# A change to a kernel

A Trainium2 kernel in Tile. Each change is traced through the code before it is run; then its result is given, and at the end why.

## The inputs

From the reference program:

~~~python
D_MODEL = 2048
BATCH = 1
SEQ = 256
DEPTH = 1
N_MIXERS = 2
EXPAND = 2
BRANCH_WIDTH = EXPAND * D_MODEL
SC_WIDTH = 3
LRU_CONV_WIDTH = 4
LRU_HEAD_DIM = 256
LRU_HEADS = BRANCH_WIDTH // LRU_HEAD_DIM
RGLRU_C = 8.0
N_CONV_LAYERS = (DEPTH + 1) // N_MIXERS
N_LRU_LAYERS = DEPTH // N_MIXERS
EPS = 1e-6
kernel_name = "hybrid_shortconv_rglru_adaln"
_drawn_inputs = setup_inputs
def setup_inputs(seed: int = 0) -> dict:
    key = jax.random.key(seed)
    ks = jax.random.split(key, 24)
    D, E, H, Dh = D_MODEL, BRANCH_WIDTH, LRU_HEADS, LRU_HEAD_DIM
    nA, nB = N_CONV_LAYERS, N_LRU_LAYERS
    f32 = jnp.float32
    n = lambda k, shape, s: jax.random.normal(k, shape, f32) * s
    x = jax.random.normal(ks[0], (BATCH, SEQ, D), f32)
    c = jax.random.normal(ks[1], (BATCH, D), f32)
    norm_g = 1.0 + n(ks[2], (DEPTH, D), 0.02)
    ada_w = n(ks[3], (DEPTH, D, 3 * D), 0.5 * D ** -0.5)
    ada_b = n(ks[4], (DEPTH, 3 * D), 0.02)
    sc_w_in = n(ks[5], (nA, D, 4 * E), D ** -0.5)
    sc_conv_w = n(ks[6], (nA, SC_WIDTH, E), SC_WIDTH ** -0.5)
    sc_w_out = n(ks[7], (nA, E, D), E ** -0.5)
    lru_w_in = n(ks[8], (nB, D, 2 * E), D ** -0.5)
    lru_conv_w = n(ks[9], (nB, LRU_CONV_WIDTH, E), LRU_CONV_WIDTH ** -0.5)
    lru_conv_b = n(ks[10], (nB, E), 0.02)
    lru_w_a = n(ks[11], (nB, H, Dh, Dh), Dh ** -0.5)
    lru_b_a = n(ks[12], (nB, H, Dh), 0.02)
    lru_w_x = n(ks[13], (nB, H, Dh, Dh), Dh ** -0.5)
    lru_b_x = n(ks[14], (nB, H, Dh), 0.02)
    a_pow_c = jax.random.uniform(ks[15], (nB, E), f32, minval=0.9, maxval=0.999)
    a0 = a_pow_c ** (1.0 / RGLRU_C)
    lru_lambda = jnp.log(a0) - jnp.log1p(-a0)
    lru_w_out = n(ks[16], (nB, E, D), E ** -0.5)
    final_g = 1.0 + n(ks[17], (D,), 0.02)
    return {
        "x": x, "c": c, "norm_g": norm_g, "ada_w": ada_w, "ada_b": ada_b,
        "sc_w_in": sc_w_in, "sc_conv_w": sc_conv_w, "sc_w_out": sc_w_out,
        "lru_w_in": lru_w_in, "lru_conv_w": lru_conv_w, "lru_conv_b": lru_conv_b,
        "lru_w_a": lru_w_a, "lru_b_a": lru_b_a, "lru_w_x": lru_w_x, "lru_b_x": lru_b_x,
        "lru_lambda": lru_lambda, "lru_w_out": lru_w_out, "final_g": final_g,
    }
def setup_inputs(seed=0):
    import zlib
    import numpy as np
    out = dict(_drawn_inputs(seed))
    spreads = {}
    factors = {'norm_g': 5.944, 'ada_b': 2.767, 'final_g': 2.829}
    for name, (base, spread) in spreads.items():
        noise = np.random.default_rng([zlib.crc32(name.encode()), seed]).standard_normal(out[name].shape)
        drawn = base * np.exp(spread * noise) if base else spread * noise
        out[name] = __import__('jax').numpy.asarray(drawn.astype(out[name].dtype))
    for name, factor in factors.items():
        out[name] = (out[name] * factor).astype(out[name].dtype)
    return out
~~~

## The kernel

This version passes the check below.

~~~python
from contextlib import ExitStack, contextmanager
import concourse.bass as bass
import concourse.tile as tile
from concourse import mybir
from concourse._compat import with_exitstack
from concourse.masks import make_identity
F32 = mybir.dt.float32
F32R = mybir.dt.float32r
AF = mybir.ActivationFunctionType
ALU = mybir.AluOpType
P = 128
D = 2048
E = 4096
T = 256
KT = D // P
NCT = E // P
TT = T // P
EPS = 1e-6
CT = 4
NCH = 4
NS = CT * NCH
ADA = [2] * 8
QUARTERS = (1, 2, 3, 0)
SLOT = 2048
ASLOT = 1024
NSLOT = KT // CT + 4 * NCH
LOAD = 0.19
ALOAD = 1.55
PRODUCTS = 0.343
VBLOCK = 0.143
VPIECE = 1.5
VSUM = 1.22
SBLOCK = 0.119
SCOPY = 1.03
SSEED = 2.05
WLAG = 6.0
ALAG = 9.0
WAHEAD = 14.0
AAHEAD = 6.0
def plan():
    steps, ready = [], [0.0] * ADA[0]
    done = {}
    pieces = [(sum(ADA[:g]), nk, i) for g, nk in enumerate(ADA) if g for i in range(4 * nk)]
    load, pe, dve, act = 0.0, 4.0, 0.0, 0.0
    burst = SLOT // P
    def ada():
        nonlocal load, dve
        k0, nk, i = pieces.pop(0)
        steps.append(("ada", k0, nk, i))
        load = max(load, dve - AAHEAD) + ALOAD
        dve = max(dve, load + 2.0) + VPIECE
        if i == 4 * nk - 1:
            ready.extend([dve + ALAG] * nk)
    def products(n, need):
        nonlocal load, pe, dve, act
        load = max(load, pe - WAHEAD)
        pe = max(pe, need, load + min(n, burst) * LOAD + WLAG) + n * PRODUCTS
        load += n * LOAD
        act = max(act, load + 2.0) + n * SBLOCK
        dve = max(dve, load + 2.0) + n * VBLOCK
    def fill():
        while pieces and max(load, dve - AAHEAD) + ALOAD + burst * LOAD + WLAG < pe:
            ada()
    order = [(ch, q) for ch in range(NCH) for q in QUARTERS]
    new = list(order)
    while new or any(k < KT for k in done.values()):
        fill()
        hi = sum(r <= pe for r in ready)
        if new:
            p = new.pop(0)
            done[p] = 0
        else:
            old = [p for p in order if done[p] < KT]
            p = old[0] if hi == KT else min(old, key=lambda p: done[p])
            while hi == done[p]:
                while len(ready) == hi:
                    ada()
                pe = max(pe, ready[hi])
                hi = sum(r <= pe for r in ready)
        products((hi - done[p]) * CT, ready[hi - 1])
        seed = done[p] > 0 and act < dve
        if done[p] == 0:
            act += SCOPY
        elif seed:
            act += SSEED
        else:
            dve += VSUM
        steps.append(("mm", *p, done[p], hi, seed))
        done[p] = hi
    while pieces:
        ada()
    return steps
@with_exitstack
def short_conv_layer(ctx: ExitStack, tc: tile.TileContext, x, c, norm_g, ada_w, ada_b, w_in, conv_w, w_out, final_g, out):
    nc = tc.nc
    PSUM = bass.MemoryType.PSUM
    line = ctx.enter_context(tc.tile_pool(name="line", bufs=1, side="right"))
    line.tile([P, 56], F32, tag="line", name="line")
    const = ctx.enter_context(tc.tile_pool(name="const", bufs=1))
    const.tile([P, 48], F32, tag="line0", name="line0")
    adap = ctx.enter_context(tc.tile_pool(name="adap", bufs=2))
    adap.tile([P, 24], F32, tag="line1", name="line1", bufs=1)
    wpool = ctx.enter_context(tc.tile_pool(name="wpool", bufs=2))
    psum = ctx.enter_context(tc.tile_pool(name="psum", bufs=3, space=PSUM))
    hpool = ctx.enter_context(tc.tile_pool(name="hpool", bufs=1, side="right"))
    line2 = ctx.enter_context(tc.tile_pool(name="line2", bufs=1, side="right"))
    line2.tile([P, 48], F32, tag="line2", name="line2")
    slots = ctx.enter_context(tc.tile_pool(name="slots", bufs=NSLOT, side="right"))
    def slot(shape, name, dtype=F32):
        return slots.tile(shape, dtype, tag="slot", name=name)
    nth = {"raw": 0, "hi": 0, "lo": 0}
    fourth = {}
    def pad(n, name, pool=wpool):
        pool.tile([P, n], F32, tag=name, name=name, bufs=1)
    def w_tile(kind, name, dtype=F32, i=None):
        if i is None:
            size = 4 if kind in fourth else 3
            i = nth[kind] % size
            nth[kind] = i + 1
        if i == 3:
            return hpool.tile([P, SLOT + 64], dtype, tag=fourth[kind], name=name)[:, 16 : 16 + SLOT]
        return wpool.tile([P, SLOT], dtype, tag=f"{kind}{i}", name=name, bufs=1)
    pad(32, "line4")
    for i in range(3):
        w_tile("lo", "place", i=i)
    pad(32, "line3")
    for kind in ("hi", "raw"):
        for i in range(3):
            w_tile(kind, "place", i=i)
    def raw_tile(name):
        return w_tile("raw", name)
    after = mybir.DependencyInfo(mybir.DependencyClass.NoSync, mybir.DependencyReason.DATA)
    @contextmanager
    def in_order():
        traced = nc.cur_bb.bb.instructions
        n = len(traced)
        yield
        last = {}
        for ins in list(traced[n:]):
            if ins.engine in last:
                tc.add_manual_dep(ins, last[ins.engine], after, reason="in order")
            last[ins.engine] = ins.name
        ended.update(last)
    @contextmanager
    def behind(last):
        traced = nc.cur_bb.bb.instructions
        n = len(traced)
        yield
        for ins in list(traced[n:]):
            if ins.engine in last:
                tc.add_manual_dep(ins, last[ins.engine], after, reason="behind")
    lined_up = {}
    @contextmanager
    def of_kind(letter):
        traced = nc.cur_bb.bb.instructions
        n = len(traced)
        yield
        for ins in list(traced[n:]):
            lined_up.setdefault((ins.engine, letter), []).append(ins)
    def interleave(engine, letters):
        left = {k: iter(v) for (e, k), v in lined_up.items() if e == engine}
        front = None
        for letter in letters:
            ins = next(left[letter])
            if front is not None:
                tc.add_manual_dep(ins, front.name, after, reason="in the order of the letters")
            front = ins
    @contextmanager
    def later(n):
        now = tc.cur_priority
        tc.cur_priority = now + n
        yield
        tc.cur_priority = now
    def first_load(raw, k):
        col = QUARTERS[0] * E
        nc.sync.dma_start(raw[:, k * CT * P : (k + 1) * CT * P], w_in[0, k * P : (k + 1) * P, col : col + CT * P])
    ended = {}
    pinned = ctx.enter_context(ExitStack())
    pinned.enter_context(in_order())
    def rows_tile(name):
        return const.tile([96, P], F32, tag="rows", name=name)
    rows1 = rows_tile("rows1")
    HX = D // 2
    GIVE = 300
    LEAD = 80
    IDLE = (3, 5)
    ON_PE = (1, 11, 13, 15)
    xt = [[slot([P, HX], f"x{t}{dh}") for dh in range(2)] for t in range(TT)]
    nc.scalar.dma_start(rows1[64:80, :], c.rearrange("o (k p) -> (o k) p", p=P))
    for t in range(TT):
        for dh in range(2):
            nc.sync.dma_start(xt[t][dh], x[t * P : (t + 1) * P, dh * HX : (dh + 1) * HX])
    nc.scalar.dma_start(rows1[0:16, :], norm_g.rearrange("o (k p) -> (o k) p", p=P))
    nc.scalar.dma_start(rows1[16:64, :], ada_b.rearrange("o (k p) -> (o k) p", p=P))
    adas = ada_w[0].rearrange("(k p) (s f) -> p k s f", p=P, s=3)
    NK0 = ADA[0]
    first_ada = []
    for n, (j, kk) in enumerate(((0, 4), (4, 4), (8, 4), (12, 2), (14, 1), (15, 1))):
        at = w_tile(("lo", "hi")[n % 2], "at0")[:, : kk * 2 * NK0 * P]
        at = at.rearrange("p (k s f) -> p k s f", k=kk, s=2)
        for i in range(0, kk, 2):
            ks = slice(i, min(i + 2, kk))
            for s in range(2):
                nc.sync.dma_start(at[:, ks, s, :], adas[:, j : j + kk, s, 0 : NK0 * P][:, ks])
        first_ada.extend(at[:, i] for i in range(kk))
    raw0 = raw_tile("raw0")
    for k in range(NK0):
        first_load(raw0, k)
    ident = const.tile([P, P], F32, tag="ident", name="ident")
    make_identity(nc, ident)
    ones = const.tile([P, 1], F32, tag="ones", name="ones")
    nc.vector.memset(ones, 1.0)
    eps_t = const.tile([P, 1], F32, tag="eps", name="eps_t")
    nc.vector.memset(eps_t, EPS)
    vec = const.tile([P, 64], F32, tag="vec", name="vec")
    cw = const.tile([P, 96], F32, tag="cw", name="cw")
    silu_c = const.tile([P, KT], F32, tag="silu", name="silu_c")
    def turn(rows, lo, n, dst):
        tp = psum.tile([P, 512], F32, tag="sm", name="tp_v", bufs=2)[:, : n - lo]
        nc.tensor.transpose(tp, rows[lo:n, :], ident[lo:n, lo:n])
        if dst is not None:
            nc.vector.tensor_copy(dst, tp)
        return tp
    def idle(n):
        for _ in range(n):
            nc.tensor.matmul(tp_idle, ident, ones[:, 0:1].to_broadcast([P, 512]), start=True, stop=True)
    warm = const.tile([P, 1], F32, tag="warm", name="warm")
    tp_idle = psum.tile([P, 512], F32, tag="sm", name="tp_idle", bufs=2)
    silu = nc.scalar.activation(silu_c, turn(rows1, 64, 80, None), AF.Silu)
    root = nc.scalar.activation(warm, eps_t, AF.Sqrt)
    tc.add_manual_dep(root.ins, silu.ins.name, after, reason="one change of table")
    idle(IDLE[0])
    tp_v = turn(rows1, 0, 64, None)
    gT = vec[:, 0:KT]
    bias = vec[:, KT : 3 * KT].rearrange("p (s k) -> p s k", s=2)
    idle(IDLE[1])
    ssq = const.tile([P, 2, TT], F32, tag="ssq", name="ssq")
    rstd = const.tile([P, TT], F32, tag="rstd", name="rstd")
    junk = hpool.tile([P, TT, HX], F32, tag="b0", name="junk")
    for t in range(TT):
        for dh in range(2):
            if t == 0:
                sq = nc.scalar.activation(junk[:, t], xt[t][dh], AF.Square, accum_out=ssq[:, dh, t : t + 1])
                tc.add_manual_dep(sq.ins, root.ins.name, after, reason="one change of table")
            else:
                nc.vector.scalar_tensor_tensor(
                    out=junk[:, t], in0=xt[t][dh], scalar=1.0, in1=xt[t][dh], op0=ALU.mult, op1=ALU.mult,
                    accum_out=ssq[:, dh, t : t + 1],
                )
    nc.vector.tensor_copy(vec, tp_v)
    nc.vector.tensor_scalar_add(bias[:, 1], bias[:, 1], 1.0)
    nc.vector.tensor_tensor(out=rstd, in0=ssq[:, 0, :], in1=ssq[:, 1, :], op=ALU.add)
    nc.scalar.activation(rstd, rstd, AF.Sqrt, bias=eps_t, scale=1.0 / D)
    nc.vector.reciprocal(rstd, rstd)
    hT = [hpool.tile([P, SLOT + 64], F32R, tag=f"b{g}", name="hT") for g in range(3)]
    hT += [hpool.tile([P, 4 * T], F32R, tag=tag, name="hT") for tag in ("b3", "big2")]
    def tokens(k, part):
        g, i = (k // 4, k % 4) if k < 12 else (k // 2 - 3, k % 2)
        o = (2 * i + part) * T
        return hT[g][:, o : o + T]
    hh_ = [tokens(k, 0) for k in range(KT)]
    hl_ = [tokens(k, 1) for k in range(KT)]
    xs = [slot([P, CT, T], f"xs{j}") for j in range(KT // CT)]
    def turn_x(j):
        tp = psum.tile([P, CT, T], F32, tag="mm", name="tp_x")
        for i in range(CT):
            for t in range(TT):
                c0 = (j * CT + i) % 8 * P
                nc.tensor.transpose(tp[:, i, t * P : (t + 1) * P], xt[t][j // 2][:, c0 : c0 + P], ident)
        return tp
    def keep_x(j, tp):
        for i in range(CT):
            k = j * CT + i
            nc.scalar.activation(xs[j][:, i], tp[:, i], AF.Copy, scale=gT[:, k : k + 1])
    mod = const.tile([P, 2, KT], F32, tag="mod", name="mod")
    def add_biases(k0, nk, sums):
        ks = slice(k0, k0 + nk)
        sums = sums.rearrange("p (s k) -> p s k", s=2)
        nc.vector.tensor_tensor(out=mod[:, :, ks], in0=sums, in1=bias[:, :, ks], op=ALU.add)
    def high_tokens(k):
        hf = xs[k // CT][:, k % CT, :]
        nc.scalar.activation(hh_[k], hf, AF.Identity, bias=mod[:, 0, k : k + 1], scale=mod[:, 1, k : k + 1])
    def low_tokens(k):
        hf = xs[k // CT][:, k % CT, :]
        nc.vector.tensor_scalar(
            out=hf, in0=hf, scalar1=mod[:, 1, k : k + 1], scalar2=mod[:, 0, k : k + 1], op0=ALU.mult, op1=ALU.add
        )
        nc.vector.tensor_tensor(out=hl_[k], in0=hf, in1=hh_[k].bitcast(F32), op=ALU.subtract)
    def modulate(k0, nk, sums):
        with of_kind("m"):
            add_biases(k0, nk, sums)
        with of_kind("t"):
            for k in range(k0, k0 + nk):
                high_tokens(k)
                low_tokens(k)
    last_low = [None]
    def hi_tile():
        return w_tile("hi", "hi", F32R)
    def lo_tile(lo_tag="lo"):
        return w_tile(lo_tag, "lo", F32R)
    def split_hi(raw, n, hi=None):
        hi = hi_tile() if hi is None else hi
        nc.scalar.copy(hi[:, :n], raw[:, :n])
        return hi
    def split_lo(raw, n, hi, lo_tag="lo", lo=None):
        lo = lo_tile(lo_tag) if lo is None else lo
        last_low[0] = nc.vector.tensor_tensor(
            out=lo[:, :n], in0=raw[:, :n], in1=hi[:, :n].bitcast(F32), op=ALU.subtract
        )
        return hi, lo
    HALF = SLOT // 2
    other_half = [None]
    def places(n):
        if n <= HALF and other_half[0]:
            tiles, other_half[0] = other_half[0], None
            return [b[:, HALF:SLOT] for b in tiles]
        tiles = raw_tile("raw_s"), hi_tile(), lo_tile()
        other_half[0] = tiles if n <= HALF else None
        return tiles
    def split(raw, n, lo_tag="lo"):
        return split_lo(raw, n, split_hi(raw, n), lo_tag)
    sums0 = psum.tile([P, 512], F32, tag="sm", name="sum0", bufs=2)
    gv0 = adap.tile([P, 2, 2 * P], F32, tag="gv", name="gv0")[:, :, 0 : NK0 * P]
    for dh in range(2):
        for t in range(TT):
            nc.scalar.activation(xt[t][dh], xt[t][dh], AF.Copy, scale=rstd[:, t : t + 1])
    def sum0(k, rows, col, tiles=range(NK0)):
        for o in range(2 * NK0):
            if o % NK0 in tiles:
                nc.tensor.matmul(
                    sums0[:, o * P : (o + 1) * P], rows[:, o // NK0, (o % NK0) * P : (o % NK0 + 1) * P],
                    col.to_broadcast([P, P]),
                    start=k == ON_PE[0] and o == 0, stop=k is None, skip_group_check=True,
                )
    for k in range(KT):
        c_k = silu_c[:, k : k + 1]
        at, gv = first_ada[k], gv0
        if k in ON_PE:
            if k == 11:
                for j in range(3):
                    keep_x(j, turn_x(j))
                tp_3 = turn_x(3)
            sum0(k, at, c_k, (0,) if k == KT - 1 else range(NK0))
            if k < KT - 1:
                continue
            at, gv = at[:, :, P : NK0 * P], gv0[:, :, P : NK0 * P]
        if k == 0:
            nc.vector.tensor_scalar_mul(gv, at, c_k)
        else:
            nc.vector.scalar_tensor_tensor(out=gv, in0=at, scalar=c_k, in1=gv, op0=ALU.mult, op1=ALU.add)
    blocks0 = [raw0[:, k * CT * P : (k + 1) * CT * P] for k in range(NK0)]
    hi0 = []
    def first_bias(k):
        sum0(None, gv0, ones[:, 0:1], (k,))
        both = sums0.rearrange("p (s k f) -> p s k f", s=2, k=NK0)[:, :, k, 0]
        nc.vector.tensor_tensor(out=mod[:, :, k], in0=both, in1=bias[:, :, k], op=ALU.add)
    def first_tokens(k, out):
        nc.scalar.activation(out, xs[0][:, k, :], AF.Identity, bias=mod[:, 0, k : k + 1], scale=mod[:, 1, k : k + 1])
    pieces0 = []
    first_bias(0)
    nc.vector.tensor_scalar(
        out=hh_[0], in0=xs[0][:, 0, :], scalar1=mod[:, 1, 0:1], scalar2=mod[:, 0, 0:1], op0=ALU.mult, op1=ALU.add
    )
    for k in range(NK0):
        hi0.append(split_hi(blocks0[k], CT * P))
        if k:
            first_tokens(k, hh_[k])
        first_tokens(k, xs[0][:, k, :])
        pieces0.append(split_lo(blocks0[k], CT * P, hi0[k]))
        if k + 1 < NK0:
            first_bias(k + 1)
        nc.vector.tensor_tensor(out=hl_[k], in0=xs[0][:, k, :], in1=hh_[k].bitcast(F32), op=ALU.subtract)
    pinned.close()
    def conv(ct, u, cv):
        nc.scalar.activation(u, cv, AF.Copy, scale=cw[:, 64 + ct : 65 + ct])
        nc.vector.scalar_tensor_tensor(
            out=u[:, 1:T], in0=cv[:, 0 : T - 1], scalar=cw[:, 32 + ct : 33 + ct], in1=u[:, 1:T], op0=ALU.mult, op1=ALU.add
        )
        nc.vector.scalar_tensor_tensor(
            out=u[:, 2:T], in0=cv[:, 0 : T - 2], scalar=cw[:, ct : ct + 1], in1=u[:, 2:T], op0=ALU.mult, op1=ALU.add
        )
    def split_y(dst, y):
        nc.scalar.copy(dst[:, :, 0, :], y)
        nc.vector.tensor_tensor(out=dst[:, :, 1, :], in0=y, in1=dst[:, :, 0, :].bitcast(F32), op=ALU.subtract)
    FOLD = 8
    TURNS = (1064, 1300, 1556, 1850)
    acc = {}
    sums = {}
    turns = []
    def ada_piece(k0, nk, piece):
        w = nk * P
        kk = ASLOT // (2 * w)
        if piece == 0:
            sums[k0] = adap.tile([P, 2, 2 * P], F32, tag="gv", name="gv")
        gv = sums[k0][:, :, 0:w]
        j = piece * kk
        at = adap.tile([P, ASLOT], F32, tag="at", name="at", bufs=4)
        at4 = at.rearrange("p (k s f) -> p k s f", k=kk, s=2)
        with of_kind("a"):
            for s in range(2):
                nc.sync.dma_start(at4[:, :, s, :], adas[:, j : j + kk, s, k0 * P : k0 * P + w])
        with later(GIVE), of_kind("s"):
            ada_sums(j, kk, at4, gv)
        if j + kk == KT:
            with later(-LEAD):
                ada_done(k0, nk, gv)
    def ada_sums(j, kk, at4, gv):
        for i in range(kk):
            c_k = silu_c[:, j + i : j + i + 1]
            if j + i == 0:
                with behind(ended):
                    nc.vector.tensor_scalar_mul(gv, at4[:, i], c_k)
            else:
                nc.vector.scalar_tensor_tensor(out=gv, in0=at4[:, i], scalar=c_k, in1=gv, op0=ALU.mult, op1=ALU.add)
    def ada_done(k0, nk, gv):
        tp = psum.tile([P, 4, P], F32, tag="sm", name="tp_g", bufs=2)
        gs = const.tile([P, 4], F32, tag="gs", name="gs", bufs=2)
        if k0 >= FOLD:
            h = P // 2
            nc.gpsimd.dma_start(gv[0:h, 0], gv[h:P, 0], accum_op=ALU.add)
            nc.gpsimd.dma_start(gv[h:P, 1], gv[0:h, 1], accum_op=ALU.add)
            nc.gpsimd.tensor_copy(gv[h:P, 0], gv[h:P, 1])
            turns.append([nc.tensor.transpose(tp[:, k, :], gv[:, 0, k * P : (k + 1) * P], ident) for k in range(nk)])
            halves = tp[:, 0:nk, :].rearrange("p k (s f) -> p s k f", s=2)
        else:
            for o in range(2 * nk):
                nc.tensor.transpose(tp[:, o, :], gv[:, o // nk, (o % nk) * P : (o % nk + 1) * P], ident)
            halves = tp[:, 0 : 2 * nk, :].rearrange("p (s k) f -> p s k f", s=2)
        with of_kind("r"):
            nc.vector.reduce_sum(
                gs[:, 0 : 2 * nk].rearrange("p (s k) -> p s k", s=2), halves, axis=mybir.AxisListType.X
            )
        modulate(k0, nk, gs[:, 0 : 2 * nk])
    opener = [None]
    products = []
    def product(dst, hi, lo, k, i, begins, left, ends):
        w, h = ((hi, hh_), (hi, hl_), (lo, hh_))[i]
        mm = last_mm[0] = nc.tensor.matmul(dst, w, h[k], start=begins and left, stop=ends, skip_group_check=True)
        products.append(mm)
        if begins and left:
            opener[0] = mm
        elif begins:
            tc.add_manual_dep(mm.ins, opener[0].ins.name, after, reason="the bank's flags are cleared first")
    def chunk_products(bank, hi, lo, o0, k, k0, k1, seed=False, late=False, parts=(0, 1, 2)):
        begins = k == k0 and not seed
        terms = [(m, i) for i in (0, 2, 1) for m in range(CT)] if late else [(m, i) for m in range(CT) for i in parts]
        for m, i in terms:
            o = slice(o0 + m * P, o0 + (m + 1) * P)
            product(bank[:, m, :], hi[:, o], lo[:, o], k, i, begins and i == 0, m % 2 == 0, 2 in parts and k == k1 - 1 and (m, i) == terms[-1])
    last_mm = [None]
    def keep(ch, q, k0, bank, seed=False):
        if k0 == 0 or seed:
            if k0 == 0:
                acc[ch, q] = slot([P, CT, T], f"acc{ch}{q}")
            with of_kind("k"):
                nc.scalar.copy(acc[ch, q], bank)
        else:
            with of_kind("v"):
                nc.vector.tensor_tensor(out=acc[ch, q], in0=bank, in1=acc[ch, q], op=ALU.add)
    def part(ch, q, k0, k1, seed):
        col = q * E + ch * CT * P
        step = SLOT // (CT * P)
        first = k0
        bank = psum.tile([P, CT, T], F32, tag="mm", name="mm_s")
        if seed:
            with of_kind("e"):
                nc.scalar.copy(bank, acc[ch, q])
        if pieces0:
            for k in range(NK0):
                chunk_products(bank, *pieces0[k], 0, k, k0, k1, late=True)
            pieces0.clear()
            k0 = NK0
        for s0 in range(k0, k1, step):
            sk = min(step, k1 - s0)
            n = sk * CT * P
            raw, hi, lo = places(n)
            with of_kind("w"):
                nc.sync.dma_start(
                    raw[:, :n].rearrange("p (k f) -> p k f", k=sk),
                    w_in[0, s0 * P : (s0 + sk) * P, col : col + CT * P].rearrange("(k p) f -> p k f", p=P),
                )
            at = len(acc) if k0 == 0 else KT
            with behind(ended if at < 3 else {}):
                with of_kind("h"):
                    halves = 2 if at == 1 else 1
                    for i in range(0, n, n // halves):
                        o = slice(i, i + n // halves)
                        split_hi(raw[:, o], n // halves, hi[:, o])
                with of_kind("l"):
                    split_lo(raw, n, hi, lo=lo)
            for i0 in range(0, sk, 2):
                for parts in ((0, 1), (2,)) if at < KT else ((0, 1, 2),):
                    for i in range(i0, min(i0 + 2, sk)):
                        chunk_products(bank, hi, lo, i * CT * P, s0 + i, k0, k1, seed, parts=parts)
        if len(acc) == 1:
            with behind(ended), of_kind("x"):
                keep_x(3, tp_3)
        keep(ch, q, first, bank, seed)
    ys = []
    def mixed(ch):
        for h in range(0, CT, 2):
            cq, vq, gq, bq = (acc[ch, q][:, h : h + 2, :] for q in QUARTERS)
            nc.vector.tensor_tensor(out=cq, in0=cq, in1=vq, op=ALU.mult)
            nc.scalar.activation(gq, gq, AF.Silu)
            for j in range(2):
                conv(ch * CT + h + j, vq[:, j, :], cq[:, j, :])
            nc.vector.tensor_tensor(out=gq, in0=gq, in1=bq, op=ALU.mult)
            nc.vector.tensor_tensor(out=vq, in0=vq, in1=gq, op=ALU.mult)
            ys.append(slot([P, 2, 2, T], f"y{len(ys)}", F32R))
            split_y(ys[-1], vq)
    LATER = (10, 14)
    whole = [0] * NCH
    for kind, *step in plan():
        if kind == "ada":
            ada_piece(*step)
        else:
            ch, k1 = step[0], step[3]
            part(*step)
            if step[2] == 0 and len(acc) in LATER:
                with tc.issue_after(last_mm[0].ins), behind(ended):
                    if len(acc) == LATER[0]:
                        rows2 = rows_tile("rows2")
                        nc.gpsimd.dma_start(rows2[:, :], conv_w.rearrange("w (k p) -> (w k) p", p=P))
                    else:
                        with of_kind("c"):
                            turn(rows2, 0, 96, cw)
            whole[ch] += k1 == KT
            if k1 == KT and whole[ch] == 4:
                mixed(ch)
    for turned_rows, n in zip(turns, TURNS):
        tc.add_manual_dep(turned_rows[0].ins, products[n].ins.name, after, reason="the folded sums are there")
        tc.add_manual_dep(products[n + 1].ins, turned_rows[-1].ins.name, after, reason="no later")
    for mm, prior in zip(products[TURNS[0] - 96 : TURNS[-1] + 192], products[TURNS[0] - 97 :]):
        tc.add_manual_dep(mm.ins, prior.ins.name, after, reason="in written order")
    interleave(mybir.EngineType.SP, (
        "wwaawaawaawaawwwaaaawwaaaawwaawaawaaaawaawwaawwaaaaaawwaawaaaaaawaawaawaaaawaawaawaaaawaawaawaawaaaa"
        "aawwaaaawaaaawwaaaawaawaaaawwaaaawaawaaaawaawaawaaaawaawaawaa"
    ))
    interleave(nc.vector.engine, (
        "lslsslslsslssllsslssllsssslslsrmslsttttslscsssslllssllssssssvlrmssltttstslssssslsslsslssssrlsmlsttst"
        "tslslsssssslslssslsssslslrmtststtsslslsssslslsssslssrlmssslttstsstlsslsssslsslsslrmssssttlttsslssls"
    ))
    interleave(nc.scalar.engine, (
        "hhhkxxxxhkhkkhkhhkhkhhkkhkhkhttkkhkhehhkhhkekehehkttekhekehkehkehkehkehttkhehkehhkhehkhettkehhkehhke"
        "hhkehtthkehhkehhkttehhkhehkhehhketthhkehhkehhkeh"
    ))
    ys.extend(slot([P, 2, 2, T], f"y{j}", F32R) for j in range(len(ys), NCT // 2))
    gate_slots = [slot([P, 2, 4, P], f"gate{j}", F32R) for j in range(2)]
    zs = [slot([P, 2, 2, T], f"z{j}") for j in range(2)]
    dram = ctx.enter_context(tc.tile_pool(name="dram", bufs=1, space=bass.MemoryType.DRAM))
    gate_row = dram.tile([1, D], F32, tag="gate_row", name="gate_row")
    nc.gpsimd.dma_start(gate_row, ada_b[0:1, 2 * D : 3 * D])
    def gate_columns(c0, n):
        if c0 < D // 2:
            return closing[0][:, D // 2 + c0 : D // 2 + c0 + n]
        flat = gate_slots[0].rearrange("p h s f -> p (h s f)").bitcast(F32)
        return flat[:, c0 % 1024 : c0 % 1024 + n]
    def gate(dc):
        return gate_columns(dc * 512, 512)
    gate_todo = [(dc, j) for dc in range(4) for j in range(0, KT, 2)]
    gacc = [None]
    turned = zs[0][:, 0].rearrange("p a f -> p (a f)")
    def gate_piece():
        if not gate_todo:
            return
        dc, j = gate_todo.pop(0)
        at = adap.tile([P, ASLOT], F32, tag="at", name="at_g", bufs=4)
        at3 = at.rearrange("p (k f) -> p k f", k=2)
        with later(GIVE):
            gate_sums(dc, j, at3)
    def gate_sums(dc, j, at3):
        nc.sync.dma_start(at3, adas[:, j : j + 2, 2, dc * 512 : (dc + 1) * 512])
        if j == 0:
            gacc[0] = adap.tile([P, 512], F32, tag="gv", name="gacc")
        ga = gacc[0]
        for i in range(2):
            s = silu_c[:, j + i : j + i + 1]
            if j + i == 0:
                nc.vector.tensor_scalar_mul(ga, at3[:, i, :], s)
            else:
                nc.vector.scalar_tensor_tensor(out=ga, in0=at3[:, i, :], scalar=s, in1=ga, op0=ALU.mult, op1=ALU.add)
        if j + 2 == KT:
            away = 64
            while away:
                nc.gpsimd.dma_start(turned[0 : P - away], ga[away:P])
                nc.gpsimd.dma_start(turned[P - away : P], ga[0:away])
                nc.gpsimd.tensor_tensor(out=ga, in0=ga, in1=turned, op=ALU.add)
                away //= 2
            nc.gpsimd.dma_start(gate_row[0:1, dc * 512 : (dc + 1) * 512], ga[0:1], accum_op=ALU.add)
    KP = 8
    EP = 4
    W = 512
    SEVEN = range(8, 16)
    SEVEN_2 = range(10, 16)
    forms = {}
    ended_silu = [None]
    def token_forms(pair, u):
        sums = zs[0][:, 1].rearrange("p a (b f) -> p (a b) f", f=P)
        a11, a12 = u[:, 0, 0:P], u[:, 1, 0:P]
        a21, a22 = u[:, 0, P:T], u[:, 1, P:T]
        s1n, s2, s3, s4 = (sums[:, j] for j in range(4))
        nc.vector.scalar_tensor_tensor(out=s1n, in0=a21, scalar=-1.0, in1=a22, op0=ALU.mult, op1=ALU.subtract)
        nc.vector.scalar_tensor_tensor(out=s2, in0=s1n, scalar=-1.0, in1=a11, op0=ALU.mult, op1=ALU.subtract)
        nc.vector.tensor_tensor(out=s3, in0=a11, in1=a21, op=ALU.subtract)
        nc.vector.tensor_tensor(out=s4, in0=a12, in1=s2, op=ALU.subtract)
        if pair < 10:
            form = gate_slots[pair - 8]
            hi, lo = form[:, 0], form[:, 1]
        elif pair < 14:
            form = adap.tile([P, ASLOT], F32R, tag="at", name="form", bufs=4).rearrange("p (h s f) -> p h s f", h=2, f=P)
            hi, lo = form[:, 0], form[:, 1]
        elif pair == 14:
            hi, lo = (adap.tile([P, 512], F32R, tag="gv", name="form_g").rearrange("p (s f) -> p s f", f=P) for _ in range(2))
        else:
            form = hpool.tile([P, 2, 4, P], F32R, tag="big2", name="form_h")
            hi, lo = form[:, 0], form[:, 1]
        forms[pair] = hi, lo
        nc.scalar.copy(hi, sums)
        nc.vector.tensor_tensor(out=lo, in0=sums, in1=hi.bitcast(F32), op=ALU.subtract)
    def load_o(raw, e0, ne, c0, n):
        nc.sync.dma_start(
            raw.rearrange("p (k f) -> p k f", k=ne),
            w_out[0, e0 * P : (e0 + ne) * P, c0 : c0 + n].rearrange("(k p) f -> p k f", p=P),
        )
    LAST = (2, 3)
    EARLY = {32 + 4 * i: j for i, j in enumerate(range(10, 16))}
    EARLY.update({55: "gate", 56: ("gated", LAST[0]), 60: ("gated", LAST[1])})
    made = {}
    to_store = []
    passed = [0]
    last_load = [None]
    def sums_of(b, s):
        yield nc.vector.tensor_tensor(
            out=s[:, 0:2], in0=b[:, 1:3], in1=b[:, 0:1].to_broadcast([P, 2, W]), op=ALU.subtract
        )
        yield nc.vector.tensor_tensor(out=s[:, 2], in0=b[:, 2], in1=s[:, 0], op=ALU.add)
        yield nc.vector.tensor_tensor(out=s[:, 3], in0=b[:, 3], in1=s[:, 2], op=ALU.subtract)
    def early_weights():
        while to_store:
            unit, sums = to_store.pop()
            made[unit] = dram.tile([P, SLOT], F32, tag=f"made{len(made)}", name="made")
            nc.scalar.dma_start(made[unit], sums)
        unit = EARLY.get(passed[0])
        passed[0] += 1
        if unit is None:
            return
        if unit == "gate":
            load = nc.sync.dma_start(turned, gate_row[0:1, 3 * W : 4 * W].partition_broadcast(P))
            tc.add_manual_dep(load.ins, last_load[0].ins.name, after, reason="the gate is done by then")
            return
        raw, sums = raw_tile("raw_u"), w_tile("lo", "sums_u")
        blocks, out = (v.rearrange("p (b f) -> p b f", f=W) for v in (raw, sums))
        if not isinstance(unit, int):
            load_o(raw, unit[1] * EP, EP, 3 * W, W)
            nc.vector.tensor_tensor(out=out, in0=blocks, in1=turned.unsqueeze(1).to_broadcast([P, EP, W]), op=ALU.mult)
        else:
            load_o(raw, 2 * unit, 2, 2 * W, 2 * W)
            list(sums_of(blocks, out))
        to_store.append((unit, sums))
    for ct in range(NS, NCT, 2):
        for q in QUARTERS:
            bank = psum.tile([P, CT, T], F32, tag="mm", name="mm_b")[:, 0:2]
            col = q * E + ct * P
            for kp in range(0, KT, KP):
                raw = raw_tile("raw")
                last_load[0] = nc.sync.dma_start(
                    raw.rearrange("p (k f) -> p k f", k=KP),
                    w_in[0, kp * P : (kp + KP) * P, col : col + 2 * P].rearrange("(k p) f -> p k f", p=P),
                )
                hi, lo = split(raw, SLOT)
                for m in range(2):
                    for i in range(KP):
                        k = kp + i
                        o = slice((i * 2 + m) * P, (i * 2 + m + 1) * P)
                        for j in range(3):
                            product(bank[:, m, :], hi[:, o], lo[:, o], k, j, k == 0 and j == 0, m == 0, k == KT - 1 and j == 2)
                gate_piece()
                early_weights()
            z = zs[q // 2][:, q % 2]
            if q == 1:
                nc.scalar.copy(z, bank)
                zc = z
            elif q == 2:
                nc.vector.tensor_tensor(out=zc, in0=bank, in1=zc, op=ALU.mult)
                for j in range(2):
                    conv(ct + j, z[:, j, :], zc[:, j, :])
                u = z
            elif q == 3:
                ended_silu[0] = nc.scalar.activation(z, bank, AF.Silu)
                nc.vector.tensor_tensor(out=u, in0=u, in1=z, op=ALU.mult)
            else:
                nc.vector.tensor_tensor(out=u, in0=bank, in1=u, op=ALU.mult)
                split_y(ys[ct // 2], u)
                if ct // 2 in SEVEN:
                    token_forms(ct // 2, u)
    early_weights()
    while gate_todo:
        gate_piece()
    HD = D // 2
    xh = []
    def xr(t, c0, n):
        return xh[c0 // HD][:, t, c0 % HD : c0 % HD + n]
    def load_x(h):
        xh.append(hpool.tile([P, TT, HD], F32, tag=f"b{h}", name="xr"))
        for t in range(TT):
            nc.sync.dma_start(xh[h][:, t], x[t * P : (t + 1) * P, h * HD : (h + 1) * HD])
    u2 = hpool.tile([P, W], F32, tag="b3", name="u2")
    closing = []
    def load_broadcast(c, src):
        nc.sync.dma_start(closing[0][:, c : c + HD], src.partition_broadcast(P))
    def load_fg(h):
        load_broadcast(h * HD, final_g.rearrange("(o d) -> o d", o=1)[:, h * HD : (h + 1) * HD])
    ends = [z.rearrange("p a b f -> p (a b f)").rearrange("p (h f) -> p h f", h=2) for z in zs]
    def load_ends(n):
        if n == AT_END - 3:
            fourth.clear()
        elif n == AT_END:
            load_x(0)
            closing.append(hpool.tile([P, D], F32, tag="b2", name="closing"))
            load_fg(0)
            load_broadcast(HD, gate_row[0:1, 0:HD])
            fourth["lo"] = "b1"
    fourth.update({"lo": "b0", "hi": "b1", "raw": "b2"})
    last_silu = ended_silu[0]
    warm2 = const.tile([P, 1], F32, tag="fs", name="warm2", bufs=2)
    early = nc.scalar.activation(warm2, eps_t, AF.Sqrt)
    tc.add_manual_dep(early.ins, last_silu.ins.name, after, reason="the table of roots is there at the end")
    AT_END = 13
    fsq = const.tile([P, TT, 3], F32, tag="fsq", name="fsq")
    part_sum = const.tile([P, TT], F32, tag="part_sum", name="part_sum")
    def y_parts(ct, t):
        return [ys[ct // 2][:, ct % 2, h, t * P : (t + 1) * P] for h in range(2)]
    def triple(dst, y, hi, lo, opens=False, ends=False):
        for i, (a, b) in enumerate(((0, hi), (0, lo), (1, hi))):
            nc.tensor.matmul(dst, y[a], b, start=opens and i == 0, stop=ends and i == 2, skip_group_check=True)
    def residual(t, c0, n, src, pr):
        r = xr(t, c0, n)
        nc.vector.tensor_tensor(out=pr, in0=src, in1=gate_columns(c0, n), op=ALU.mult)
        nc.vector.tensor_tensor(out=r, in0=r, in1=pr, op=ALU.add)
    def weighted(t, c0, n, pr, at):
        r = xr(t, c0, n)
        nc.scalar.activation(pr, r, AF.Square, scale=D**-0.5, accum_out=fsq[:, t, at : at + 1])
        nc.vector.tensor_tensor(out=r, in0=r, in1=closing[0][:, c0 : c0 + n], op=ALU.mult)
    def seven(j, raw, sums, ready, bank, p1, p6, p75, opens, last):
        hi, lo = hi_tile(), lo_tile("raw")
        b, s, bh, bl = (v.rearrange("p (b f) -> p b f", f=W) for v in (raw, sums, hi, lo))
        steps = [] if ready else sums_of(b, s)
        all_sums = last_low[0]
        for i, step in enumerate(steps):
            if i == 0:
                tc.add_manual_dep(step.ins, last_low[0].ins.name, after, reason="the pair in front comes first")
                nc.scalar.copy(bh[:, 1:4], b[:, 1:4])
            all_sums = step
        if ready:
            nc.scalar.copy(bh[:, 1:4], b[:, 1:4])
        low = nc.vector.tensor_tensor(out=bl[:, 1:4], in0=b[:, 1:4], in1=bh[:, 1:4].bitcast(F32), op=ALU.subtract)
        tc.add_manual_dep(low.ins, all_sums.ins.name, after, reason="the sums' cast runs beside the low part")
        sh, sl = (v.rearrange("p (b f) -> p b f", f=W) for v in split(sums, SLOT, "raw"))
        def f(i):
            return [forms[j][h][:, i] for h in range(2)]
        triple(p1, y_parts(2 * j, 0), bh[:, 1], bl[:, 1], opens, last)
        triple(bank(0, 1), y_parts(2 * j + 1, 0), bh[:, 3], bl[:, 3])
        triple(bank(0, 0), f(3), bh[:, 2], bl[:, 2])
        triple(p75[:, 0], f(2), sh[:, 1], sl[:, 1], opens, last)
        triple(p75[:, 1], f(0), sh[:, 0], sl[:, 0], opens, last)
        triple(p6, f(1), sh[:, 2], sl[:, 2], opens, last)
        triple(bank(1, 1), y_parts(2 * j + 1, 1), sh[:, 3], sl[:, 3])
    def gather(p1, p6, p75):
        add = lambda out, a, b: nc.vector.tensor_tensor(out=out, in0=a, in1=b, op=ALU.add)
        nc.scalar.copy(ends[0][:, 1], p1)
        add(u2, p6, ends[0][:, 1])
        add(ends[1][:, 1], p75[:, 0], u2)
        add(ends[0][:, 0], p75[:, 1], u2)
        add(ends[1][:, 0], p75[:, 1], ends[1][:, 1])
    def columns(c0, order, sevens, bank, p1, p6, p75, whole, loads=None):
        for n, j in enumerate(order):
            raw = w_tile("raw" if n == 0 and c0 == 0 else "lo", "raw_o")
            ready = c0 > 0 and j in made
            if ready:
                blocks = raw.rearrange("p (b f) -> p b f", f=W)
                e = 2 * j * P
                nc.sync.dma_start(blocks[:, 1], w_out[0, e : e + P, c0 + W : c0 + 2 * W])
                nc.sync.dma_start(blocks[:, 2:4].rearrange("p b f -> p (b f)"), w_out[0, e + P : e + 2 * P, c0 : c0 + 2 * W])
            else:
                load_o(raw, 2 * j, 2, c0, 2 * W)
            if loads:
                loads(n)
            if j in sevens:
                sums = w_tile("lo", "sums_o")
                if ready:
                    nc.sync.dma_start(sums, made[j])
                seven(j, raw, sums, ready, bank, p1, p6, p75, j == sevens[0], j == sevens[-1])
                if j == sevens[-1]:
                    gather(p1, p6, p75)
                continue
            hi, lo = split(raw, SLOT, "raw")
            places = [(t, k, d) for t in range(TT) for k in range(2) for d in range(2)]
            if n == 0 and c0:
                places.sort(key=lambda p: p[2])
            for t, k, d in places:
                o = slice((k * 2 + d) * W, (k * 2 + d + 1) * W)
                triple(
                    bank(t, d), y_parts(2 * j + k, t), hi[:, o], lo[:, o],
                    n == 0 and k == 0, j == order[-1] and k == 1 and (whole or d == 1),
                )
    def extra_banks():
        return [psum.tile([P, W], F32, tag="sm", name="mm_1", bufs=2) for _ in range(2)]
    def wide_bank(name):
        return psum.tile([P, 2, W], F32, tag="mm", name=name)
    p75 = wide_bank("mm_7")
    wide = [wide_bank("mm_w") for _ in range(TT)]
    columns(
        0, (0, 1, 8, 2, 9, 3, 10, 4, 11, 5, 12, 13, 6, 14, 15, 7), SEVEN,
        lambda t, d: wide[t][:, d], *extra_banks(), p75, True, load_ends,
    )
    for t in range(TT):
        c = ends[t].rearrange("p h f -> p (h f)")
        nc.vector.tensor_tensor(out=c, in0=wide[t].rearrange("p h f -> p (h f)"), in1=c, op=ALU.add)
    for t in range(TT):
        c = ends[t].rearrange("p h f -> p (h f)")
        with later(350):
            residual(t, 0, 2 * W, c, c)
            weighted(t, 0, 2 * W, c, 0)
    def finish(t):
        fs = const.tile([P, 1], F32, tag="fs", name="fs", bufs=2)
        nc.scalar.activation(fs, fsq[:, t, 2:3], AF.Sqrt, bias=part_sum[:, t : t + 1])
        nc.vector.reciprocal(fs, fs)
        for c0, n, vector in ((0, 512, True), (512, 512, False), (1536, 512, True), (1024, 512, False)):
            dd = slice(c0, c0 + n)
            r = xr(t, c0, n)
            if c0 == 1536:
                nc.vector.scalar_tensor_tensor(out=r, in0=po[t], scalar=fs, in1=closing[0][:, dd], op0=ALU.mult, op1=ALU.mult)
            elif vector:
                nc.vector.tensor_scalar_mul(r, r, fs)
            else:
                nc.scalar.activation(r, r, AF.Copy, scale=fs)
            nc.sync.dma_start(out[t * P : (t + 1) * P, dd], r)
    def load_last(n):
        if n == AT_X - 3:
            fourth.clear()
        elif n == AT_X:
            load_x(1)
            nc.sync.dma_start(gate_columns(HD, HD), gate_row[0:1, HD:D].partition_broadcast(P))
            load_fg(1)
    AT_X = 8
    halves = [wide_bank("mm_o") for _ in range(2)]
    p75 = wide_bank("mm_7")
    po = extra_banks()
    columns(
        2 * W, (0, 1, 10, 2, 11, 3, 12, 13, 8, 14, 15, 9), SEVEN_2,
        lambda t, d: halves[d][:, t], *po, p75, False, load_last,
    )
    def out_mm(bank, t, ep, hi, lo):
        for i in range(EP):
            o = slice(i * W, (i + 1) * W)
            triple(bank, y_parts(ep * EP + i, t), hi[:, o], lo[:, o], False, ep == LAST[-1] and i == EP - 1)
    for ep in LAST:
        raw = w_tile("lo", "raw_o")
        load_o(raw, ep * EP, EP, 2 * W, W)
        hi, lo = split(raw, SLOT, "raw")
        for t in range(TT):
            out_mm(halves[0][:, t], t, ep, hi, lo)
    def move(t):
        c = ends[t][:, 1]
        nc.vector.tensor_tensor(out=c, in0=halves[1][:, t], in1=c, op=ALU.add)
        nc.vector.tensor_tensor(out=c, in0=c, in1=gate(3), op=ALU.mult)
        nc.vector.tensor_tensor(out=c, in0=c, in1=xr(t, 3 * W, W), op=ALU.add)
        nc.scalar.copy(po[t], c)
    def gated_piece(ep):
        raw = w_tile("lo", "raw_o")
        nc.sync.dma_start(raw, made["gated", ep])
        return raw
    def third(t):
        c = ends[t][:, 0]
        nc.vector.tensor_tensor(out=c, in0=halves[0][:, t], in1=c, op=ALU.add)
        residual(t, 2 * W, W, c, c)
    def third_weighted(t):
        weighted(t, 2 * W, W, ends[t][:, 0], 1)
        ps = part_sum[:, t : t + 1]
        nc.vector.reduce_sum(ps, fsq[:, t, 0:2], axis=mybir.AxisListType.X)
        nc.vector.tensor_scalar_add(ps, ps, EPS)
    with in_order():
        late = []
        for t, ep in enumerate(LAST):
            raw = gated_piece(ep)
            hi = split_hi(raw, SLOT)
            move(t)
            late.append((ep, *split_lo(raw, SLOT, hi, "raw")))
        for ep, hi, lo in late:
            out_mm(po[0], 0, ep, hi, lo)
        third(0)
        third_weighted(0)
        third(1)
        for t in range(TT):
            nc.scalar.activation(ends[t][:, 1], po[t], AF.Square, scale=D**-0.5, accum_out=fsq[:, t, 2:3])
            finish(t)
            if t == 0:
                third_weighted(1)
                for ep, hi, lo in late:
                    out_mm(po[1], 1, ep, hi, lo)
_INS = ["x", "c", "norm_g", "ada_w", "ada_b", "sc_w_in", "sc_conv_w", "sc_w_out", "final_g"]
def kernel(**inputs):
    import numpy as _np
    import concourse.bacc as _bacc
    from concourse.bass_utils import run_bass_kernel_spmd as _run
    nc = _bacc.Bacc("TRN2", target_bir_lowering=False, num_devices=1)
    arrays, args = {}, []
    for name in _INS:
        a = _np.ascontiguousarray(inputs[name])
        if name in ("x", "sc_conv_w"):
            a = a.reshape(a.shape[1:])
        arrays[f"in_{name}_dram"] = a
        args.append(nc.dram_tensor(f"in_{name}_dram", a.shape, mybir.dt.from_np(a.dtype), kind="ExternalInput").ap())
    args.append(nc.dram_tensor("out_0_dram", (T, D), F32, kind="ExternalOutput").ap())
    with tile.TileContext(nc, schedule_with_timeline_sim=True) as tc:
        short_conv_layer(tc, *args)
    r = _run(nc, [arrays], core_ids=[0])
    return r.results[0]["out_0_dram"].reshape(1, T, D)
~~~

## The check

Each version is built for the chip and then run in the instruction-level simulator with its race detector on. The run must end, and the outputs must be finite and agree with the reference within bounds. A version can fail by a data race, a semaphore race, a deadlock, NaN or inf, wrong values, a read of memory that it has not written, or a refusal by the build. The simulator fills memory that was never written with NaN and refuses most reads of bytes that still belong to an earlier tile. Tile gives a tile its slot at its first write; tiles of one tag take their slots in the order in which the code first writes them, while other ready work may be reordered; a deadlock over slots is found when the kernel is built.

## Change 1, to the kernel above

~~~diff
--- before.py
+++ after.py
@@ -591,7 +591,7 @@
     EP = 4
     W = 512
     SEVEN = range(8, 16)
-    SEVEN_2 = range(10, 16)
+    SEVEN_2 = range(9, 16)
     forms = {}
     ended_silu = [None]
     def token_forms(pair, u):
@@ -773,6 +773,7 @@
         add(ends[0][:, 0], p75[:, 1], u2)
         add(ends[1][:, 0], p75[:, 1], ends[1][:, 1])
     def columns(c0, order, sevens, bank, p1, p6, p75, whole, loads=None):
+        in_turn = [j for j in order if j in sevens]
         for n, j in enumerate(order):
             raw = w_tile("raw" if n == 0 and c0 == 0 else "lo", "raw_o")
             ready = c0 > 0 and j in made
@@ -789,8 +790,8 @@
                 sums = w_tile("lo", "sums_o")
                 if ready:
                     nc.sync.dma_start(sums, made[j])
-                seven(j, raw, sums, ready, bank, p1, p6, p75, j == sevens[0], j == sevens[-1])
-                if j == sevens[-1]:
+                seven(j, raw, sums, ready, bank, p1, p6, p75, j == in_turn[0], j == in_turn[-1])
+                if j == in_turn[-1]:
                     gather(p1, p6, p75)
                 continue
             hi, lo = split(raw, SLOT, "raw")
@@ -847,7 +848,7 @@
     p75 = wide_bank("mm_7")
     po = extra_banks()
     columns(
-        2 * W, (0, 1, 10, 2, 11, 3, 12, 13, 8, 14, 15, 9), SEVEN_2,
+        2 * W, (0, 10, 1, 11, 2, 9, 3, 12, 13, 8, 14, 15), SEVEN_2,
         lambda t, d: halves[d][:, t], *po, p75, False, load_last,
     )
     def out_mm(bank, t, ep, hi, lo):
~~~

### Trace

1. The diff, in order.
   - `SEVEN_2` becomes 9..15: pair 9 uses the seven-product form in the second column half and reads `forms[9]`, which is `gate_slots[1]`.
   - `in_turn` lists the sevens in visiting order. It now decides `opens`, `last` and the `gather` trigger, touching p1, p6 and p75.
   - The second order becomes `(0, 10, 1, 11, 2, 9, 3, 12, 13, 8, 14, 15)`. This affects tags lo0..2, b1, hi and raw, and PSUM tags mm and sm.

2. First `columns` call. Its order gives `in_turn` = 8,9,10,11,12,13,14,15. The ends are 8 and 15, equal to `sevens[0]` and `sevens[-1]`, so its flags are unchanged.

3. Second call. `in_turn` = 10,11,9,12,13,14,15. Pair 10 opens at n=1 and pair 15 closes at n=11. With `sevens[0]`=9, opening would have come third and cleared earlier sums; `j == in_turn[0]` prevents that. p1, p6, p75[:,0] and p75[:,1] each fill a 2 KiB bank, so four starts clear four separate banks.

4. Coverage: the order holds 0,1,2,3,8 direct and 9..15 as sevens. That is pairs 0..3 and 8..15. `LAST = (2, 3)` with EP=4 covers blocks 8..15, which are pairs 4..7. All 16 pairs are in third-column sums once. For column 3, pairs 4..7 come through `made["gated", ep]`. Nothing is doubled.

5. Are the halves' banks opened before a seven adds to them? n=0 is j=0, direct; `n == 0 and k == 0` starts all four (t,d) banks. Pair 10 at n=1 then adds to bank(0,1), bank(0,0) and bank(1,1) with start false. The same destinations order these writes.

6. Pair 9's weights. `EARLY` makes only 10..15, so `ready` is false and `load_o(raw, 18, 2, 1024, 1024)` fills 2x1024 elements, the whole tile. Blocks are (k0,d0),(k0,d1),(k1,d0),(k1,d1), as in the first call. `sums_of` writes s0..s3 before `split(sums)`. Its manual dependency points at `last_low[0]`, the earlier split of j=2, so it points backwards and makes no cycle.

7. Is `forms[9]` still intact? `token_forms` writes `gate_slots[pair - 8]`, index 1. The late load `gate_columns(HD, HD)` lands in `gate_slots[0]`, offset 0, 1024 columns. That holds `forms[8]`, and pair 8 runs direct in the second call, so its last read is in the first. Slot 1 has no later writer. `y_parts(18)` and `y_parts(19)` stay in `ys[9]`.

8. Slots in PSUM. Tag mm has three buffers: old p75, wide[0], wide[1]. First writes now are halves[0], halves[1] (`places.sort` by d), then p75 at n=1. The releases come from the first gather and the two `wide` adds, all traced earlier. p75 comes one step sooner but needs nothing later. Tag sm: p1 before p6 inside `seven`, matching po[0], po[1].

9. SBUF rotation. `fourth.clear()` fires at n=5, after pair 9's raw has been taken. If that raw is the b1 tile, its readers are all in n=5, while `load_x(1)` claims b1 at n=8. The counter may be 4 when size falls to 3, giving index 1, a legal tag. One more lo tile, pair 9's sums at n=5, only shifts indices; each release has earlier readers.

10. Stop flags. `order[-1]` was 9, direct, giving stop on d==1. Now it is 15, a seven, and `triple(bank(...))` there passes no stop, so halves[1] never gets one before `move` reads it. Does that break? `skip_group_check=True` is set. The Trainium skill's PSUM page states that `last_mm` behaves as 0x0 and that a synchronised mid-group read is allowed. In the printed kernel, `chunk_products` stops only `(m, i) == terms[-1]`, m=3, so the bank of m=0,1 is read by `keep` without any stop. The missing flag changes neither data nor bits.

11. Gather now runs after the last pair. It writes `ends` after their residual readers in trace order; `move` and `third` follow. po[t] is then overwritten by `nc.scalar.copy(po[t], c)`, and the later matmuls add, since p1 and p6 matmuls set those bits over full banks. Bank(1,0) for pair 9 is missing directly but returns through `add(ends[1][:, 0], ...)`.

12. `load_last` at n=8 overwrites `closing`'s gate half; its readers `residual(t, 0, 2 * W, ...)` are traced before, so a write-after-read edge holds it. Their lower priority delays but cannot cycle.

13. Weighing: the riskiest points are the absent stop, covered by step 10, and the form of pair 9 surviving, closed by `flat = gate_slots[0]`. Precision changes little, as pair 9 already uses this form in the first half. A pass is forecast.

Verdict before the run: it passes the check (chance of passing: 88 in 100).

### Result

The version passed the check. It also gave the right result on a Trainium2 chip.

## Why change 1 passed

A near version read memory that it had not written, or went out of bounds:

~~~text
RuntimeError: Attempt to read data for psum tensor mm_1_8973 (id: 113) accessed memory that's potentially conflicting with
  - mm_1_8427 (line 807, id: 108)
~~~

From that version to this one:

~~~diff
--- before.py
+++ after.py
@@ -774,4 +774,5 @@
         add(ends[1][:, 0], p75[:, 1], ends[1][:, 1])
     def columns(c0, order, sevens, bank, p1, p6, p75, whole, loads=None):
+        in_turn = [j for j in order if j in sevens]
         for n, j in enumerate(order):
             raw = w_tile("raw" if n == 0 and c0 == 0 else "lo", "raw_o")
@@ -790,6 +791,6 @@
                 if ready:
                     nc.sync.dma_start(sums, made[j])
-                seven(j, raw, sums, ready, bank, p1, p6, p75, j == sevens[0], j == sevens[-1])
-                if j == sevens[-1]:
+                seven(j, raw, sums, ready, bank, p1, p6, p75, j == in_turn[0], j == in_turn[-1])
+                if j == in_turn[-1]:
                     gather(p1, p6, p75)
                 continue
~~~

The easiest break was the opening of the seven-product sums. The new order visits pair 10 at n=1, pair 11 at n=3 and pair 9 only at n=5, while `sevens[0]` is 9. The line that keeps it right is `in_turn = [j for j in order if j in sevens]`: `j == in_turn[0]` gives the `start` flags to pair 10.

The near version differs only in using `sevens[0]` and `sevens[-1]` where this one uses `in_turn[0]` and `in_turn[-1]`. There pair 10's `triple(p1, ...)` ran without `start`. Its bank came from `extra_banks` under tag "sm", where the first half's matmuls had left the written bits set, so the matmul adds to old data. The message says this: a read for `mm_1_8973` meets bytes of `mm_1_8427`. The message does not name the instruction; pair 10's first product into p1 is the likely one.

Had that passed, pair 9's `start` would have cleared the bits and its products would have overwritten the sums of pairs 10 and 11 (not run). The end was safe either way, since both `sevens[-1]` and `in_turn[-1]` are 15. The rule is the Trainium skill's PSUM page: a matmul without `first_mm` accumulates where the bit is set. The message confirms that the simulator treats this as a read.

The trace in hindsight. The forecast was right. Step 3 decided it: it names `j == in_turn[0]` as the guard. Step 3 is incomplete, though. Its "cleared earlier sums" describes the later harm at pair 9; the first fault without the guard is pair 10 adding to the first half's leftover bank, which is what the message reports. Recounted: pair 10 is at n=1, pair 9 at n=5, and `fourth.clear()` at AT_X - 3 = 5. The result shows that the missing stop on `halves[1]` in step 10, the slot order in step 8 and the tile rotation of step 9 do no harm. It does not show whether the counter of step 9 was in fact 4, which was left uncounted.

To carry over. When the visiting order of accumulated pieces changes, check that the start flag goes to the piece visited first and the closing read follows the piece visited last, not the smallest and largest index. In a reused PSUM bank, a first matmul without start adds to whatever data the bank holds wherever the written bits are still set.
